# A change to a kernel

A Trainium2 kernel in raw Bass for eight cores. Each change is traced through the code before it is run; then its result is given, and at the end why.

## The inputs

From the reference program:

~~~python
D_MODEL = 1024
BATCH = 16
SEQ = 2048
DEPTH = 1
N_META = 16
POOL_WIDTH = 512
POOL_WINDOWS = (2, 4, 8, 16)
POOL_GROUP = POOL_WIDTH // len(POOL_WINDOWS)
HEAD_DIM = 64
N_HEADS = 8
N_KV_HEADS = 2
Q_PER_KV = N_HEADS // N_KV_HEADS
ATTN_WIDTH = N_HEADS * HEAD_DIM
KV_WIDTH = N_KV_HEADS * HEAD_DIM
WINDOW = 128
BLOCK = 128
ROT_DIM = HEAD_DIM // 4
ROPE_THETA = 500000.0
MIX_WIDTH = POOL_WIDTH + ATTN_WIDTH
IN_WIDTH = POOL_WIDTH + ATTN_WIDTH + 2 * KV_WIDTH
N_GROUPS = 4
EXPERTS_PER_GROUP = 4
N_EXPERTS = N_GROUPS * EXPERTS_PER_GROUP
TOP_K = 2
D_EXPERT = 256
EPS = 1e-6
NEG_INF = -1e30
kernel_name = "hymba_pool_swa_sink_hmoe"
def setup_inputs(seed: int = 0) -> dict:
    key = jax.random.key(seed)
    ks = jax.random.split(key, 20)
    f32 = jnp.float32
    n = lambda k, shape, s: jax.random.normal(k, shape, f32) * s
    return {
        "x": n(ks[0], (BATCH, SEQ, D_MODEL), 1.0),
        "meta_tokens": n(ks[1], (N_META, D_MODEL), 1.0),
        "attn_norm_gain": 1.0 + n(ks[2], (DEPTH, D_MODEL), 0.02),
        "w_in": n(ks[3], (DEPTH, D_MODEL, IN_WIDTH), D_MODEL ** -0.5),
        "w_pool": n(ks[4], (DEPTH, len(POOL_WINDOWS), POOL_GROUP, POOL_GROUP), POOL_GROUP ** -0.5),
        "pool_scale": 1.0 + n(ks[5], (DEPTH, POOL_WIDTH), 0.02),
        "q_norm_gain": 1.0 + n(ks[6], (DEPTH, HEAD_DIM), 0.02),
        "k_norm_gain": 1.0 + n(ks[7], (DEPTH, HEAD_DIM), 0.02),
        "attn_sinks": n(ks[8], (DEPTH, N_HEADS), 0.5),
        "w_out": n(ks[9], (DEPTH, MIX_WIDTH, D_MODEL), MIX_WIDTH ** -0.5),
        "ffn_norm_gain": 1.0 + n(ks[10], (DEPTH, D_MODEL), 0.02),
        "w_group_router": n(ks[11], (DEPTH, D_MODEL, N_GROUPS), D_MODEL ** -0.5),
        "w_expert_router": n(ks[12], (DEPTH, D_MODEL, N_EXPERTS), D_MODEL ** -0.5),
        "w_gate": n(ks[13], (DEPTH, N_EXPERTS, D_MODEL, D_EXPERT), D_MODEL ** -0.5),
        "w_up": n(ks[14], (DEPTH, N_EXPERTS, D_MODEL, D_EXPERT), D_MODEL ** -0.5),
        "w_down": n(ks[15], (DEPTH, N_EXPERTS, D_EXPERT, D_MODEL), D_EXPERT ** -0.5),
    }
~~~

## The kernel

This version passes the check below. Parts that the changes do not touch are left out, as marked.

~~~python
import math
import contextlib
import numpy as np
import concourse.bass as bass
import concourse.mybir as mybir
from concourse.bass_utils import run_bass_kernel_spmd
F32 = mybir.dt.float32
BF16 = mybir.dt.bfloat16
I32 = mybir.dt.int32
ALU = mybir.AluOpType
AF = mybir.ActivationFunctionType
AX = mybir.AxisListType
D = 1024
SEQ = 2048
NSEQ = 2
NT = 32
NE = 16
NTT = NSEQ * SEQ // 128
NCL = 24
NJ = (NSEQ * SEQ + NCL * 127) // 128
NLANE = 4
NMH = 6
SEGL = -(-NJ // NLANE)
MROW = 1552
CLA = (0, 0, 0, 1, 2, 2)
CLB = (1, 2, 3, 3, 3, 1)
WROW = 8 * 512 + 2 * 1024
POOLW = (2, 4, 8, 16)
EPS = 1e-6
THETA = 500000.0
INV_FREQ = [1.0 / (THETA ** (i / 8.0)) for i in range(8)]
class Op:
    __slots__ = ("eng", "fn", "r", "w", "dma", "deps", "sig", "sigval", "blk", "cost", "nb", "ps", "idx", "end", "known")
LAT = 180.0
LAT_SELF = 60.0
class PT:
    def __init__(self, name, banks):
        self.name, self.banks, self.base, self.left = name, banks, None, 0
        self.free_at = 0.0
        self.accs = []
class Tracker:
# ... lines 42 to 48 left out
        self.cnt = {}
# ... lines 50 to 54 left out
    def seg(self, slot, stage):
        if not self.noseg:
            self.cur = (slot, stage)
# ... lines 58 to 71 left out
    def sem(self, key):
        if key not in self.sems:
            self.sems[key] = self.stack.enter_context(self.nc.semaphore("s_" + key))
            self.cnt[key] = 0
        return self.sems[key]
    def op(self, eng, fn, r=(), w=(), dma=None, cost=300.0, nb=0.0, ps=()):
        o = Op()
        o.eng, o.fn, o.r, o.w, o.dma = eng, fn, tuple(r), tuple(w), dma
        o.deps, o.sig, o.sigval, o.blk = [], dma is not None, 0, self.blk
        o.cost, o.nb, o.ps, o.end, o.known = cost, nb, tuple(ps), None, None
        for p in o.ps:
            p.left += 1
        if self.cur is not None:
            self.step_ops.setdefault(self.cur, []).append(o)
        else:
            self.ops.append(o)
        return o
# ... lines 89 to 127 left out
        def ready(o):
            t = o.nb
            for d in o.deps:
                lat = (0.0 if o.eng == "pe" else LAT_SELF) if d.eng == o.eng and d.dma is None else LAT
                if d.end + lat > t:
                    t = d.end + lat
            return t
# ... lines 135 to 213 left out
    def flush(self, place=False):
# ... lines 215 to 251 left out
        with self.nc.Block() as blk:
            for eng in engs:
                def body(e, eng=eng):
                    dmakeys = []
                    for o in ops:
# ... lines 257 to 261 left out
                        if o.sig:
                            ins.then_inc(self.sems[o.dma or o.eng], 16 if o.dma else 1)
                        if o.dma and o.dma not in dmakeys:
                            dmakeys.append(o.dma)
                    know = self.know[eng]
                    for key in dmakeys:
                        if know.get(key, 0) < self.cnt[key]:
                            e.wait_ge(self.sems[key], self.cnt[key])
                            know[key] = self.cnt[key]
                getattr(blk, reg[eng])(body)
        self.blk += 1
def build_nc():
    nc = bass.Bass("TRN2", target_bir_lowering=False)
    dr = {}
    def din(name, shape):
        dr[name] = nc.dram_tensor(name, list(shape), F32, kind="ExternalInput").ap()
# ... lines 278 to 291 left out
    out = nc.dram_tensor("out", [NSEQ * SEQ, D], F32, kind="ExternalOutput").ap()
    mh = nc.dram_tensor("mh", [NSEQ * SEQ, MROW], F32, kind="Internal").ap()
    wscr = nc.dram_tensor("wscr", [NE * 128, WROW], BF16, kind="Internal").ap()
    with contextlib.ExitStack() as st:
        T = Tracker(nc, st)
        def sb(name, shape, dt=F32):
            return st.enter_context(nc.sbuf_tensor(name, list(shape), dt))
        ident = sb("ident", [128, 128], BF16)
        tri = sb("tri", [128, 128], BF16)
        ones128 = sb("ones128", [128, 128], BF16)
        Acum = sb("Acum", [128, NTT + 1, NCL], BF16)
        A24 = sb("A24", [128, NTT, NCL], BF16)
        OR = sb("OR", [128, NTT, 128], BF16)
        rkq = sb("rkq", [128, NTT])
        tokc = sb("tokc", [128, NTT], BF16)
        pio = sb("pio", [128, 1])
        def phase1():
            TPS = SEQ // 128
            with contextlib.ExitStack() as s1:
                def sb1(name, shape, dt=F32):
                    return s1.enter_context(nc.sbuf_tensor("p1_" + name, list(shape), dt))
                psum = s1.enter_context(nc.psum_tensor("p1_ps", [128, 4096], F32))
                def P(fn, r=(), w=(), cost=300.0, **kw):
                    return T.op("pool", fn, r=r, w=w, cost=cost, **kw)
                def V(fn, r=(), w=(), cost=300.0, **kw):
                    return T.op("dve", fn, r=r, w=w, cost=cost, **kw)
                def A(fn, r=(), w=(), cost=300.0, **kw):
                    return T.op("act", fn, r=r, w=w, cost=cost, **kw)
                def E(fn, r=(), w=(), cost=300.0, **kw):
                    return T.op("pe", fn, r=r, w=w, cost=cost, **kw)
                def load(dst, src, key, w, r=(), kb=64, nb=0.0, **kw):
                    T.op("sp", lambda e: e.dma_start(out=dst, in_=src, **kw), r=r, w=w, dma=key,
                         cost=2000.0 + kb * 5.0, nb=nb)
# ... lines 325 to 340 left out
                CG = sb1("CG", [128, 17, 10, 16])
                SG = sb1("SG", [128, 17, 10, 16])
# ... lines 343 to 346 left out
                LG = sb1("LG", [128, NTT, 20])
                RB = sb1("RB", [128, 4, 96])
                rkt = sb1("rkt", [128, 4, NCL])
                rkv = sb1("rkv", [128, 3, 4])
                rki = sb1("rki", [128, 4], I32)
                iori = sb1("iori", [128, 128], I32)
                iorf = sb1("iorf", [128, 128], BF16)
                pioi = sb1("pioi", [128, 1], I32)
                tokci = sb1("tokci", [128, NTT], I32)
                uring = [sb1("ur%d" % i, [128, 512], BF16) for i in range(3)]
                vring = [sb1("vr%d" % i, [128, 2, 65], BF16) for i in range(3)]
# ... lines 358 to 382 left out
                nps = [0]
                def pt(name, banks):
                    nps[0] += 1
                    p = PT("%s%d" % (name, nps[0]), banks)
                    return p, "ps_" + p.name
                def f32of(p, lo, hi):
                    return psum[:, p.base * 512 + lo:p.base * 512 + hi]
                def bf16of(p, lo, hi):
                    return psum[:, p.base * 512:(p.base + 1) * 512].bitcast(BF16)[:, lo:hi]
                sgi = [0]
                def stage(parts, cast, kb):
                    s_ = sgi[0] % 3
                    sgi[0] += 1
                    for j, (dst, src) in enumerate(parts):
                        ks = ["stg%d_%d" % (s_, i) for i in ((j,) if len(parts) == 2 else (0, 1))]
                        load(dst(stg[s_]), src, "L_stg%d_%d" % (s_, j), ks, kb=kb)
                    cast(stg[s_], ["stg%d_%d" % (s_, j) for j in range(2)])
                def xload(lt, nb=0.0):
                    s5 = (lt + 1) % 5
                    load(xt[s5][:], dr["x"][lt * 128:(lt + 1) * 128, :], "D_xt%d" % s5, ["xt%d" % s5], kb=512, nb=nb)
# ... lines 403 to 407 left out
                    def cast(t, ks, c=c):
                        A(lambda e: e.activation(out=win[:, c, :], in_=t[:, 0:1280], func=AF.Copy, scale=ag_t[:, c:c + 1]),
                          r=ks + ["ag_t"], w=["win%d" % c], cost=1340.0)
# ... lines 411 to 413 left out
                WIN = ["win%d" % c for c in range(8)]
# ... lines 415 to 486 left out
                for g, w_ in enumerate(POOLW):
# ... lines 488 to 506 left out
                    P(lambda e, ph=ph, w_=w_: e.affine_select(out=ph, in_=ph, pattern=[[-1, 16]], compare_op=ALU.is_ge,
                                                              fill=0.0, base=w_ - 17, channel_multiplier=1), r=[k3], w=[k3])
                    V(lambda e, g=g, ph=ph: e.tensor_copy(out=Pm[0:16, g, :], in_=ph[0:16, :]), r=[k3, "Pm"], w=["Pm"])
                H1SET = ["identf", "pf0", "pf1"] + ["pg%d" % g for g in range(4)] + ["ph%d" % g for g in range(4)]
                H1SET2 = ["ang", "tA", "tB", "angi", "sinT", "cosT", "nsinT", "mq", "mk"]
                P(lambda e: e.memset(ones128[:], 1.0), w=["ones128"])
                P(lambda e: e.memset(Acum[:, 0, :], 0.0), w=["Acum"])
                for i in range(NMH):
                    P(lambda e, i=i: e.memset(mhs[i][:, 1536:MROW], 0.0), w=["gate%d" % i], cost=100.0)
                P(lambda e: e.iota(iori[:], pattern=[[1, 128]], base=0, channel_multiplier=0), w=["iori"])
                P(lambda e: e.iota(pioi[:], pattern=[[0, 1]], base=0, channel_multiplier=1), w=["pioi"])
                P(lambda e: e.iota(tokci[:], pattern=[[1, NTT]], base=0, channel_multiplier=0), w=["tokci"])
                V(lambda e: e.tensor_copy(out=iorf[:], in_=iori[:]), r=["iori"], w=["iorf"])
                V(lambda e: e.tensor_copy(out=pio[:], in_=pioi[:]), r=["pioi"], w=["pio"])
                V(lambda e: e.tensor_copy(out=tokc[:], in_=tokci[:]), r=["tokci"], w=["tokc"])
                P(lambda e: e.memset(tri[:], 1.0), w=["tri"])
                P(lambda e: e.affine_select(out=tri[:], in_=tri[:], pattern=[[1, 128]], compare_op=ALU.is_gt,
                                            fill=0.0, base=0, channel_multiplier=-1), r=["tri"], w=["tri"])
                wop = mb
                wplb = xb[1][:, 0:512]
                wplT = xb[1][:, 512:1024]
                def fold_weights():
                    def cast(t, ks):
                        V(lambda e: e.tensor_copy(out=wplb, in_=t[:, 0:512]), r=ks, w=["xb1"], cost=500.0)
                    stage([(lambda t: t[:, 0:512].rearrange("p (g d) -> p g d", g=4), dr["w_pool"].rearrange("g c d -> c g d"))],
                          cast, 256)
                    p, kp = pt("wt", 1)
                    def tr(e):
                        for g in range(4):
                            ins = e.transpose(out=bf16of(p, g * 128, (g + 1) * 128), in_=wplb[:, g * 128:(g + 1) * 128], identity=ident[:])
                        return ins
                    E(tr, r=["xb1", "ident"], w=[kp], ps=[p], cost=400.0)
# ... lines 539 to 543 left out
                        def cast(t, ks, g=g):
                            A(lambda e: e.activation(out=wop[g % 2][:], in_=t[:, 0:1024], func=AF.Copy), r=ks, w=["mb%d" % (g % 2)],
                              cost=1050.0)
                        stage([(lambda t: t[:, 0:1024], dr["w_out"][g * 128:(g + 1) * 128, :])], cast, 512)
                        q, kq = pt("wf", 2)
                        def mm(e, g=g, q=q):
                            for nh in range(2):
                                ins = e.matmul(f32of(q, nh * 512, (nh + 1) * 512), lhsT=wplT[:, g * 128:(g + 1) * 128],
                                               rhs=wop[g % 2][:, nh * 512:(nh + 1) * 512], start=True, stop=True)
                            return ins
# ... lines 554 to 557 left out
                        def cast(t, ks, hl=hl):
                            A(lambda e: e.activation(out=woa[:, hl, :], in_=t[:, 0:1024], func=AF.Copy), r=ks, w=["woa%d" % hl],
                              cost=1050.0)
# ... lines 561 to 567 left out
                WOA = ["woa%d" % h for h in range(4)]
                def rstd_chain(src, n_inv, dst, kin, kout):
                    A(lambda e: e.activation(out=dst, in_=src, func=AF.Ln, scale=n_inv, bias=eps_t[:]),
                      r=[kin, "eps_t"], w=[kout], cost=300.0)
                    A(lambda e: e.activation(out=dst, in_=dst, func=AF.Exp, scale=-0.5), r=[kout], w=[kout], cost=200.0)
                def stageA(a, c, gt=None):
# ... lines 574 to 583 left out
                    def t1(e):
                        for k in range(8):
                            ins = e.transpose(out=bf16of(p, k * 128, (k + 1) * 128), in_=xb[s2][:, k * 128:(k + 1) * 128],
                                              identity=ident[:])
                        return ins
# ... lines 589 to 599 left out
                    qu, _ = pt("pu", 1)
                    def mm(lo, hi, dst):
                        def f(e):
                            for k in range(8):
                                ins = e.matmul(dst(), lhsT=xT[s2][:, k, :], rhs=win[:, k, lo:hi], start=(k == 0), stop=(k == 7))
                            return ins
                        return f
# ... lines 607 to 636 left out
                    def t2(e):
                        for b in range(5):
                            ins = e.transpose(out=bf16of(p2, b * 128, (b + 1) * 128), in_=qff[:, b * 128:(b + 1) * 128],
                                              identity=ident[:])
                        return ins
# ... lines 642 to 649 left out
                    else:
                        V(lambda e: e.tensor_copy(out=qkring[gt % 3][:], in_=bf16of(p2, 0, 640)), r=[kp2], w=["qkr%d" % (gt % 3)],
                          ps=[p2], cost=560.0)
                def stageB(a, gt, first):
                    s2 = a % 2
                    cur, prv = gt % 3, (gt - 1) % 3
                    p, kp = pt("mx", 1)
                    def pm(e):
                        for gp in range(4):
                            cs = slice(gp * 128, (gp + 1) * 128)
                            e.matmul(f32of(p, gp * 128, gp * 128 + 128), lhsT=uring[cur][:, cs], rhs=Pd[:, gp, :], start=True, stop=False)
                            ins = e.matmul(f32of(p, gp * 128, gp * 128 + 16), lhsT=(um if first else uring[prv])[:, cs],
                                           rhs=(Pm if first else Pp)[:, gp, :], start=False, stop=True)
                        return ins
# ... lines 664 to 668 left out
                    def score(keys, q):
                        def f(e):
                            for g in range(2):
                                pr = slice(g * 64, (g + 1) * 64)
                                ins = e.matmul(f32of(q, g * 512, (g + 1) * 512), lhsT=keys[pr, 512:640], rhs=qc[pr, 0:512],
                                               start=True, stop=True)
                            return ins
                        return f
# ... lines 677 to 706 left out
                    E(pv, r=rr, w=[kv, "yt%d" % s2], ps=[v], cost=1300.0)
                    def heads(lo, hi):
                        return psum[:, v.base * 512:(v.base + 2) * 512].rearrange("p (g x) -> p g x", g=2)[:, :, 0:260].rearrange(
                            "p g (b d) -> p g b d", b=4)[:, :, :, lo:hi]
# ... lines 711 to 719 left out
                    def ty(e):
                        for b in range(4):
                            ins = e.transpose(out=bf16of(t, b * 128, (b + 1) * 128), in_=yt[s2][:, b * 128:(b + 1) * 128],
                                              identity=ident[:])
                        return ins
# ... lines 725 to 755 left out
                    def t3(e):
                        for k in range(8):
                            ins = e.transpose(out=bf16of(q, k * 128, (k + 1) * 128), in_=mb[s6][:, k * 128:(k + 1) * 128],
                                              identity=ident[:])
                        return ins
# ... lines 761 to 765 left out
                    def rt_(e):
                        for k in range(8):
                            ins = e.matmul(f32of(u, 0, 20), lhsT=mTt[s2][:, k, :], rhs=wr[:, k, :], start=(k == 0), stop=(k == 7))
                        return ins
# ... lines 770 to 772 left out
                def route(g0, n):
                    R = RB[:, 0:n, :]
                    L = LG[:, g0:g0 + n, :]
                    gl = L[:, :, 0:4]
                    el = L[:, :, 4:20].rearrange("p t (g e) -> p t g e", g=4)
                    def c(lo, hi):
                        return R[:, :, lo:hi]
                    gmax, gsum, gprob = c(20, 21), c(22, 23), c(23, 24)
# ... lines 781 to 785 left out
                    LGK = ["LG%d" % i for i in range(g0, g0 + n)]
                    def RV(fn):
                        V(fn, r=[k] + LGK, w=[k], cost=230.0)
                    def TT(o, a, b, op):
                        RV(lambda e: e.tensor_tensor(out=o, in0=a, in1=b, op=op))
# ... lines 791 to 827 left out
                    def rk(e):
                        e.matmul(f32of(q, 0, n * NCL), lhsT=tri[:], rhs=An.rearrange("p t c -> p (t c)"), start=True, stop=False)
                        return e.matmul(f32of(q, 0, n * NCL), lhsT=ones128[:],
                                        rhs=Acum[:, g0:g0 + n, :].rearrange("p t c -> p (t c)"), start=False, stop=True)
# ... lines 832 to 854 left out
                    for i in range(n):
# ... lines 856 to 859 left out
                        T.op("sp", lambda e, s6=s6, r0=r0: e.dma_start(out=mh[r0:r0 + 128, :], in_=mhs[s6][:]),
                             r=["h1t%d" % s6, "mb%d" % s6, "gate%d" % s6], dma="S_mhs%d" % s6, cost=5500.0)
                def conv(k, nb):
                    r0, c0 = (k // 3) * 128, (k % 3) * 2048
                    T.op("pool", lambda e: e.dma_start(out=wscr[r0:r0 + 128, c0:c0 + 2048], in_=dr["w_exp"][r0:r0 + 128, c0:c0 + 2048]),
                         w=["wscr%d" % (k % 4)], dma="C_%d" % (k % 4), cost=6000.0, nb=nb)
                BATCH = {4: 0, 8: 4, 12: 8, 16: 12, 20: 16, 24: 20, 28: 24, 31: 28, 32: 31}
# ... lines 867 to 883 left out
        def experts():
            with contextlib.ExitStack() as s1:
                def sb1(name, shape, dt=F32):
                    return s1.enter_context(nc.sbuf_tensor("e_" + name, list(shape), dt))
                psum = s1.enter_context(nc.psum_tensor("e_ps", [128, 4096], F32))
                def P(fn, r=(), w=(), cost=300.0, **kw):
                    return T.op("pool", fn, r=r, w=w, cost=cost, **kw)
                def V(fn, r=(), w=(), cost=180.0, **kw):
                    return T.op("dve", fn, r=r, w=w, cost=cost, **kw)
                def A(fn, r=(), w=(), cost=300.0, **kw):
                    return T.op("act", fn, r=r, w=w, cost=cost, **kw)
                def E(fn, r=(), w=(), cost=300.0, **kw):
                    return T.op("pe", fn, r=r, w=w, cost=cost, **kw)
                NM, NY = 5, 3
                regs = {}
                def limit(e, v):
                    if v not in regs:
                        regs[v] = e.to_reg(v)
                    return dict(bounds_check=regs[v], oob_is_err=False)
                wbuf = [[sb1("w%s%d" % (n, i), [128, WROW], BF16) for i in range(NLANE)] for n in "ab"]
                mhb = [sb1("mhb%d" % i, [128, MROW]) for i in range(NM)]
                mTt = [sb1("mTt%d" % i, [128, 8, 128], BF16) for i in range(3)]
                sg = [sb1("sg%d" % i, [128, 2, 256]) for i in range(3)]
                hid = [sb1("hid%d" % i, [128, 2, 256], BF16) for i in range(3)]
                hidT = [sb1("hidT%d" % i, [128, 4, 128], BF16) for i in range(3)]
                ybuf = [sb1("ybuf%d" % i, [128, 1024]) for i in range(NY)]
                sc = sb1("sc", [128, 6, NCL])
                sci = sb1("sci", [128, NCL], I32)
                uio_i = sb1("uio_i", [128, NJ, NCL], I32)
                uio = sb1("uio", [128, NJ, NCL])
                ucmp = sb1("ucmp", [128, NJ, NCL])
                utmp = sb1("utmp", [128, NJ, NCL])
                dAB = [sb1("d" + n, [128, NCL]) for n in "AB"]
                ex = [sb1("ex" + n, [128, NJ + 1]) for n in "AB"]
                same = [sb1("same" + n, [128, NLANE * SEGL]) for n in "AB"]
                widx = [sb1("widx" + n, [128, NJ], I32) for n in "AB"]
                qm = sb1("qm", [128, NTT, NCL])
                qt = sb1("qt", [128, NTT])
                OQ = sb1("OQ", [128, NTT, NJ], BF16)
                OV = sb1("OV", [128, NTT, 2, NJ], BF16)
                p1 = sb1("p1", [128, 1])
                p2 = sb1("p2", [128, 1])
                tokf = sb1("tokf", [128, 2, NJ])
                toki = sb1("toki", [128, NJ], I32)
                nps = [0]
                def pt(name, banks):
                    nps[0] += 1
                    p = PT("%s%d" % (name, nps[0]), banks)
                    return p, "eps_" + p.name
                def f32of(p, lo, hi):
                    return psum[:, p.base * 512 + lo:p.base * 512 + hi]
                def bf16of(p, lo, hi):
                    return psum[:, p.base * 512:(p.base + 1) * 512].bitcast(BF16)[:, lo:hi]
                P(lambda e: e.iota(uio_i[:], pattern=[[1, NJ], [0, NCL]], base=0, channel_multiplier=0), w=["uio_i"], cost=1500.0)
                p, kp = pt("cn", 1)
                E(lambda e: e.matmul(f32of(p, 0, NCL), lhsT=ones128[:], rhs=Acum[:, NTT, :], start=True, stop=True), w=[kp], ps=[p])
                cnt, nuf, bse, pm = sc[:, 0, :], sc[:, 1, :], sc[:, 4, :], sc[:, 5, :]
                cum = [sc[:, 2, :], sc[:, 3, :]]
                k = "sc"
                def SV(fn, **kw):
                    V(fn, r=[k], w=[k], **kw)
                V(lambda e: e.tensor_scalar(out=cnt, in0=f32of(p, 0, NCL), scalar1=127.0, scalar2=1.0 / 128, op0=ALU.add, op1=ALU.mult),
                  r=[kp], w=[k], ps=[p])
                SV(lambda e: e.tensor_scalar(out=cnt, in0=cnt, scalar1=-0.499, scalar2=None, op0=ALU.add))
                V(lambda e: e.tensor_copy(out=sci[:], in_=cnt), r=[k], w=["sci"])
                V(lambda e: e.tensor_copy(out=nuf, in_=sci[:]), r=["sci"], w=[k])
                SV(lambda e: e.tensor_copy(out=cum[0], in_=nuf))
                src = 0
                for sh in (1, 2, 4, 8, 16):
                    a_, b_ = cum[src], cum[1 - src]
                    SV(lambda e, a_=a_, b_=b_, sh=sh: e.tensor_copy(out=b_[:, 0:sh], in_=a_[:, 0:sh]))
                    SV(lambda e, a_=a_, b_=b_, sh=sh: e.tensor_tensor(out=b_[:, sh:NCL], in0=a_[:, sh:NCL], in1=a_[:, 0:NCL - sh],
                                                                      op=ALU.add))
                    src = 1 - src
                cumu = cum[src]
                SV(lambda e: e.tensor_tensor(out=bse, in0=cumu, in1=nuf, op=ALU.subtract))
                V(lambda e: e.tensor_tensor(out=qm[:], in0=A24[:], in1=bse.unsqueeze(1).to_broadcast([128, NTT, NCL]), op=ALU.mult),
                  r=[k], w=["qm"], cost=900.0)
                V(lambda e: e.tensor_reduce(out=qt[:], in_=qm[:], axis=AX.X, op=ALU.add), r=["qm"], w=["qt"], cost=900.0)
                V(lambda e: e.tensor_tensor(out=qt[:], in0=qt[:], in1=rkq[:], op=ALU.add), r=["qt"], w=["qt"])
                V(lambda e: e.tensor_copy(out=uio[:], in_=uio_i[:]), r=["uio_i"], w=["uio"], cost=900.0)
                V(lambda e: e.tensor_scalar(out=p1[:], in0=pio[:], scalar1=1.0, scalar2=None, op0=ALU.add), w=["p1"])
                V(lambda e: e.tensor_scalar(out=p2[:], in0=pio[:], scalar1=float(NSEQ * SEQ + 1), scalar2=None, op0=ALU.add), w=["p2"])
                q, kq = pt("tt", 1)
                for h in range(2):
                    hs_ = slice(h * NTT // 2, (h + 1) * NTT // 2)
                    V(lambda e, hs_=hs_: e.tensor_tensor(
                        out=OQ[:, hs_, :], in0=uio[:, :, 0].unsqueeze(1).to_broadcast([128, NTT // 2, NJ]),
                        in1=qt[:, hs_].unsqueeze(2).to_broadcast([128, NTT // 2, NJ]), op=ALU.is_equal),
                      r=["uio", "qt"], w=["OQ%d" % h], cost=1000.0)
                    V(lambda e, hs_=hs_: e.tensor_scalar(out=OV[:, hs_, 0, :], in0=OQ[:, hs_, :], scalar1=p1[:], scalar2=None, op0=ALU.mult),
                      r=["OQ%d" % h, "p1"], w=["OVa%d" % h], cost=600.0)
                    V(lambda e, hs_=hs_: e.tensor_tensor(out=OV[:, hs_, 1, :], in0=OQ[:, hs_, :],
                                                         in1=tokc[:, hs_].unsqueeze(2).to_broadcast([128, NTT // 2, NJ]), op=ALU.mult),
                      r=["OQ%d" % h], w=["OVb%d" % h], cost=1000.0)
                    def tt(e, h=h):
                        for i in range(h * NTT // 2, (h + 1) * NTT // 2):
                            ins = e.matmul(f32of(q, 0, 2 * NJ), lhsT=OR[:, i, :], rhs=OV[:, i, :, :].rearrange("p a b -> p (a b)"),
                                           start=(i == 0), stop=(i == NTT - 1))
                        return ins
                    E(tt, r=["OVa%d" % h, "OVb%d" % h], w=[kq], ps=[q], cost=2000.0)
                V(lambda e: e.tensor_scalar(out=tokf[:, 0, :], in0=f32of(q, 0, NJ), scalar1=0.0, scalar2=p2[:], op0=ALU.is_equal,
                                            op1=ALU.mult), r=[kq, "p2"], w=["tokf0"], ps=[q])
                V(lambda e: e.tensor_tensor(out=tokf[:, 0, :], in0=f32of(q, 0, NJ), in1=tokf[:, 0, :], op=ALU.add), r=[kq, "tokf0"],
                  w=["tokf0"], ps=[q])
                V(lambda e: e.tensor_scalar(out=tokf[:, 1, :], in0=f32of(q, NJ, 2 * NJ), scalar1=128.0, scalar2=-1.0, op0=ALU.mult,
                                            op1=ALU.add), r=[kq], w=["tokf1"], ps=[q])
                V(lambda e: e.tensor_tensor(out=tokf[:, 0, :], in0=tokf[:, 0, :], in1=tokf[:, 1, :], op=ALU.add), r=["tokf0", "tokf1"],
                  w=["tokf0"])
                V(lambda e: e.tensor_copy(out=toki[:], in_=tokf[:, 0, :]), r=["tokf0"], w=["toki"])
                V(lambda e: e.tensor_tensor(out=ucmp[:], in0=cumu.unsqueeze(1).to_broadcast([128, NJ, NCL]), in1=uio[:], op=ALU.is_le),
                  r=[k, "uio"], w=["ucmp"], cost=1500.0)
                for x, (cl, d, ex_, sm, wi) in enumerate(zip((CLA, CLB), dAB, ex, same, widx)):
                    kx = "x%d" % x
                    seq = [4 * (c // 6) + cl[c % 6] for c in range(NCL)]
                    seq.append(seq[-1])
                    for c in range(NCL):
                        P(lambda e, c=c, d=d, v=float(seq[c + 1] - seq[c]): e.memset(d[:, c:c + 1], v), w=["d%d_%d" % (x, c)], cost=60.0)
                    V(lambda e, d=d: e.tensor_tensor(out=utmp[:], in0=ucmp[:], in1=d[:].unsqueeze(1).to_broadcast([128, NJ, NCL]),
                                                     op=ALU.mult), r=["ucmp"] + ["d%d_%d" % (x, c) for c in range(NCL)], w=["utmp"],
                      cost=1500.0)
                    V(lambda e, ex_=ex_: e.tensor_reduce(out=ex_[:, 0:NJ], in_=utmp[:], axis=AX.X, op=ALU.add), r=["utmp"], w=[kx + "e"],
                      cost=1500.0)
                    P(lambda e, sm=sm: e.memset(sm[:], 0.0), w=[kx + "s"], cost=100.0)
                    for l in range(NLANE):
                        lo, hi = l * SEGL, min((l + 1) * SEGL, NJ)
                        V(lambda e, sm=sm, ex_=ex_, lo=lo, hi=hi: e.tensor_tensor(
                            out=sm[:, lo + 1:hi], in0=ex_[:, lo + 1:hi], in1=ex_[:, lo:hi - 1], op=ALU.is_equal),
                          r=[kx + "e", kx + "s"], w=[kx + "s"], cost=100.0)
                    V(lambda e, ex_=ex_, s0=128.0 * seq[0]: e.tensor_scalar(
                        out=ex_[:, 0:NJ], in0=ex_[:, 0:NJ], scalar1=128.0, scalar2=pio[:], op0=ALU.mult, op1=ALU.add),
                      r=[kx + "e", kx + "s"], w=[kx + "e"])
                    V(lambda e, ex_=ex_, s0=128.0 * seq[0]: e.tensor_scalar(
                        out=ex_[:, 0:NJ], in0=ex_[:, 0:NJ], scalar1=s0, scalar2=None, op0=ALU.add), r=[kx + "e"], w=[kx + "e"])
                    V(lambda e, ex_=ex_, sm=sm: e.scalar_tensor_tensor(
                        out=ex_[:, 0:NJ], in0=sm[:, 0:NJ], scalar=65536.0, in1=ex_[:, 0:NJ], op0=ALU.mult, op1=ALU.add),
                      r=[kx + "e", kx + "s"], w=[kx + "e"])
                    V(lambda e, ex_=ex_, wi=wi: e.tensor_copy(out=wi[:], in_=ex_[:, 0:NJ]), r=[kx + "e"], w=["widx%d" % x])
                for i in range(NM):
                    A(lambda e, i=i: e.activation(out=mhb[i][:], in_=uio[:].rearrange("p a b -> p (a b)")[:, 0:1].to_broadcast([128, MROW]),
                                                  func=AF.Copy, scale=0.0), r=["uio"], w=["mhb%d" % i], cost=1500.0)
                def tile(n, t):
                    l, sm, s3, sy = t // SEGL, n % NM, n % 3, n % NY
                    kw = ["w%d_%d" % (x, l) for x in range(2)]
                    wt = [wbuf[x][l] for x in range(2)]
                    first = t % SEGL == 0
                    for x in range(2):
                        T.op("pool", lambda e, x=x: e.indirect_dma_start(
                            out=wt[x][:, :], out_offset=None, in_=wscr,
                            in_offset=bass.IndirectOffsetOnAxis(ap=widx[x][:, t:t + 1], axis=0), **({} if first else limit(e, NE * 128 - 1))),
                            r=["widx%d" % x], w=[kw[x]], dma="G_w%d_%d" % (x, l), cost=8000.0)
                    km = "mhb%d" % sm
                    T.op("pool", lambda e: e.indirect_dma_start(
                        out=mhb[sm][:, :], out_offset=None, in_=mh,
                        in_offset=bass.IndirectOffsetOnAxis(ap=toki[:, t:t + 1], axis=0),
                        **limit(e, NSEQ * SEQ - 1)), r=["toki"], w=[km], dma="G_mhb%d" % sm, cost=6000.0)
                    mbv = mhb[sm][:, 0:512].bitcast(BF16)
                    p, kp = pt("tm", 1)
                    def tr(e):
                        for k in range(8):
                            ins = e.transpose(out=bf16of(p, k * 128, (k + 1) * 128), in_=mbv[:, k * 128:(k + 1) * 128], identity=ident[:])
                        return ins
                    E(tr, r=[km], w=[kp], ps=[p], cost=600.0)
                    kmt = "mTt%d" % s3
                    V(lambda e: e.tensor_copy(out=mTt[s3][:].rearrange("p k t -> p (k t)"), in_=bf16of(p, 0, 1024)), r=[kp], w=[kmt],
# ... lines 1049 to 1051 left out
                        def gu(e, x=x, g=g):
                            for k in range(8):
                                ins = e.matmul(f32of(g, 0, 512), lhsT=mTt[s3][:, k, :], rhs=wt[x][:, k * 512:(k + 1) * 512],
                                               start=(k == 0), stop=(k == 7))
                            return ins
# ... lines 1057 to 1064 left out
                    def th(e):
                        for x in range(2):
                            for fc in range(2):
                                ins = e.transpose(out=bf16of(q, (2 * x + fc) * 128, (2 * x + fc + 1) * 128),
                                                  in_=hid[s3][:, x, fc * 128:(fc + 1) * 128], identity=ident[:])
                        return ins
# ... lines 1071 to 1075 left out
                    def dn(e):
                        for nh in range(2):
                            for c in range(4):
                                lo = 4096 + (c % 2) * 1024 + nh * 512
                                ins = e.matmul(f32of(y, nh * 512, (nh + 1) * 512), lhsT=hidT[s3][:, c, :], rhs=wt[c // 2][:, lo:lo + 512],
                                               start=(c == 0), stop=(c == 3))
                        return ins
# ... lines 1083 to 1100 left out
_NC_CACHE = {}
def kernel(x, meta_tokens, attn_norm_gain, w_in, w_pool, pool_scale, q_norm_gain, k_norm_gain,
# ... lines 1103 to 1105 left out
    B = x.shape[0]
# ... lines 1107 to 1144 left out
    return np.concatenate(outs, axis=0)
~~~

## The check

Each version is built for the chip and then run in the instruction-level simulator with its race detector on. The run must end, and the outputs must be finite and agree with the reference within bounds. A version can fail by a data race, a semaphore race, a deadlock, NaN or inf, wrong values, a read of memory that it has not written, or a refusal by the build. The simulator fills memory that was never written with NaN and refuses most reads of bytes that still belong to an earlier tile. The race detector takes semaphore waits and drains, with what follows from them, as order. Queue order serves between TensorE's matmuls and transposes, except in the row-tile case below; on another engine it does not order a compute instruction's write after an earlier compute instruction's read, whatever the distance. It also counts as data races, when nothing orders them, two engines on one PSUM bank and 32-partition quadrant, reads included; two matmuls from different row tiles of one tiling mode into one bank and quadrant; and two Pool instructions in which different Q7 cores both read or both write the same 16 partitions, the cores being counted from each operand's start partition. A wait on an engine's compute instruction covers its earlier compute instructions. Most reads of SBUF or PSUM bytes last written under another tensor's name are refused, padding included.

## Change 1, to the kernel above

~~~diff
--- before.py
+++ after.py
@@ -18,7 +18,7 @@
 NTT = NSEQ * SEQ // 128
 NCL = 24
 NJ = (NSEQ * SEQ + NCL * 127) // 128
-NLANE = 4
+NLANE = 3
 NMH = 6
 SEGL = -(-NJ // NLANE)
 MROW = 1552
@@ -305,6 +305,11 @@
         rkq = sb("rkq", [128, NTT])
         tokc = sb("tokc", [128, NTT], BF16)
         pio = sb("pio", [128, 1])
+        dAB = sb("dAB", [128, 2, NCL])
+        lmask = sb("lmask", [128, 2, NJ])
+        triu = sb("triu", [128, 2, NCL], BF16)
+        ioj = sb("ioj", [128, NJ], BF16)
+        p12 = sb("p12", [128, 2])
         def phase1():
             TPS = SEQ // 128
             with contextlib.ExitStack() as s1:
@@ -347,6 +352,8 @@
                 LG = sb1("LG", [128, NTT, 20])
                 RB = sb1("RB", [128, 4, 96])
                 rkt = sb1("rkt", [128, 4, NCL])
+                ioji = sb1("ioji", [128, NJ], I32)
+                trf = sb1("trf", [128, 2, NCL])
                 rkv = sb1("rkv", [128, 3, 4])
                 rki = sb1("rki", [128, 4], I32)
                 iori = sb1("iori", [128, 128], I32)
@@ -519,6 +526,24 @@
                 V(lambda e: e.tensor_copy(out=iorf[:], in_=iori[:]), r=["iori"], w=["iorf"])
                 V(lambda e: e.tensor_copy(out=pio[:], in_=pioi[:]), r=["pioi"], w=["pio"])
                 V(lambda e: e.tensor_copy(out=tokc[:], in_=tokci[:]), r=["tokci"], w=["tokc"])
+                for x, cl in enumerate((CLA, CLB)):
+                    seq = [4 * (c // 6) + cl[c % 6] for c in range(NCL)]
+                    seq.append(seq[-1])
+                    for c in range(NCL):
+                        P(lambda e, x=x, c=c, v=float(seq[c + 1] - seq[c]): e.memset(dAB[:, x, c:c + 1], v), w=["dAB"], cost=80.0)
+                P(lambda e: e.memset(lmask[:], 65536.0), w=["lmask"], cost=150.0)
+                for l in range(NLANE):
+                    P(lambda e, l=l: e.memset(lmask[:, :, l * SEGL:l * SEGL + 1], 0.0), r=["lmask"], w=["lmask"], cost=80.0)
+                P(lambda e: e.memset(trf[:], 1.0), w=["trf"], cost=100.0)
+                for x in range(2):
+                    P(lambda e, x=x: e.affine_select(out=trf[:, x, :], in_=trf[:, x, :], pattern=[[1, NCL]], compare_op=ALU.is_ge,
+                                                     fill=0.0, base=-x, channel_multiplier=-1), r=["trf"], w=["trf"], cost=150.0)
+                V(lambda e: e.tensor_copy(out=triu[:], in_=trf[:]), r=["trf"], w=["triu"])
+                P(lambda e: e.iota(ioji[:], pattern=[[1, NJ]], base=0, channel_multiplier=0), w=["ioji"], cost=200.0)
+                V(lambda e: e.tensor_copy(out=ioj[:], in_=ioji[:]), r=["ioji"], w=["ioj"])
+                V(lambda e: e.tensor_scalar(out=p12[:, 0:1], in0=pio[:], scalar1=1.0, scalar2=None, op0=ALU.add), r=["pio"], w=["p12"])
+                V(lambda e: e.tensor_scalar(out=p12[:, 1:2], in0=pio[:], scalar1=float(NSEQ * SEQ + 1), scalar2=None, op0=ALU.add),
+                  r=["pio"], w=["p12"])
                 P(lambda e: e.memset(tri[:], 1.0), w=["tri"])
                 P(lambda e: e.affine_select(out=tri[:], in_=tri[:], pattern=[[1, 128]], compare_op=ALU.is_gt,
                                             fill=0.0, base=0, channel_multiplier=-1), r=["tri"], w=["tri"])
@@ -907,22 +932,20 @@
                 hid = [sb1("hid%d" % i, [128, 2, 256], BF16) for i in range(3)]
                 hidT = [sb1("hidT%d" % i, [128, 4, 128], BF16) for i in range(3)]
                 ybuf = [sb1("ybuf%d" % i, [128, 1024]) for i in range(NY)]
-                sc = sb1("sc", [128, 6, NCL])
-                sci = sb1("sci", [128, NCL], I32)
-                uio_i = sb1("uio_i", [128, NJ, NCL], I32)
-                uio = sb1("uio", [128, NJ, NCL])
-                ucmp = sb1("ucmp", [128, NJ, NCL])
-                utmp = sb1("utmp", [128, NJ, NCL])
-                dAB = [sb1("d" + n, [128, NCL]) for n in "AB"]
-                ex = [sb1("ex" + n, [128, NJ + 1]) for n in "AB"]
-                same = [sb1("same" + n, [128, NLANE * SEGL]) for n in "AB"]
-                widx = [sb1("widx" + n, [128, NJ], I32) for n in "AB"]
+                nt = sb1("nt", [128, 3])
+                nti = sb1("nti", [128, 1], I32)
+                cu = sb1("cu", [128, 2, NCL])
+                pm = sb1("pm", [128, 3, NCL])
+                exp_ = sb1("exp_", [128, 2])
+                dia = sb1("dia", [128, 2, 128], BF16)
+                ex = sb1("ex", [128, 2, NJ])
+                sm = sb1("sm", [128, 2, NJ])
+                widx = sb1("widx", [128, 2, NJ], I32)
                 qm = sb1("qm", [128, NTT, NCL])
                 qt = sb1("qt", [128, NTT])
+                qtb = sb1("qtb", [128, NTT], BF16)
                 OQ = sb1("OQ", [128, NTT, NJ], BF16)
                 OV = sb1("OV", [128, NTT, 2, NJ], BF16)
-                p1 = sb1("p1", [128, 1])
-                p2 = sb1("p2", [128, 1])
                 tokf = sb1("tokf", [128, 2, NJ])
                 toki = sb1("toki", [128, NJ], I32)
                 nps = [0]
@@ -934,56 +957,70 @@
                     return psum[:, p.base * 512 + lo:p.base * 512 + hi]
                 def bf16of(p, lo, hi):
                     return psum[:, p.base * 512:(p.base + 1) * 512].bitcast(BF16)[:, lo:hi]
-                P(lambda e: e.iota(uio_i[:], pattern=[[1, NJ], [0, NCL]], base=0, channel_multiplier=0), w=["uio_i"], cost=1500.0)
                 p, kp = pt("cn", 1)
-                E(lambda e: e.matmul(f32of(p, 0, NCL), lhsT=ones128[:], rhs=Acum[:, NTT, :], start=True, stop=True), w=[kp], ps=[p])
-                cnt, nuf, bse, pm = sc[:, 0, :], sc[:, 1, :], sc[:, 4, :], sc[:, 5, :]
-                cum = [sc[:, 2, :], sc[:, 3, :]]
-                k = "sc"
-                def SV(fn, **kw):
-                    V(fn, r=[k], w=[k], **kw)
-                V(lambda e: e.tensor_scalar(out=cnt, in0=f32of(p, 0, NCL), scalar1=127.0, scalar2=1.0 / 128, op0=ALU.add, op1=ALU.mult),
-                  r=[kp], w=[k], ps=[p])
-                SV(lambda e: e.tensor_scalar(out=cnt, in0=cnt, scalar1=-0.499, scalar2=None, op0=ALU.add))
-                V(lambda e: e.tensor_copy(out=sci[:], in_=cnt), r=[k], w=["sci"])
-                V(lambda e: e.tensor_copy(out=nuf, in_=sci[:]), r=["sci"], w=[k])
-                SV(lambda e: e.tensor_copy(out=cum[0], in_=nuf))
-                src = 0
-                for sh in (1, 2, 4, 8, 16):
-                    a_, b_ = cum[src], cum[1 - src]
-                    SV(lambda e, a_=a_, b_=b_, sh=sh: e.tensor_copy(out=b_[:, 0:sh], in_=a_[:, 0:sh]))
-                    SV(lambda e, a_=a_, b_=b_, sh=sh: e.tensor_tensor(out=b_[:, sh:NCL], in0=a_[:, sh:NCL], in1=a_[:, 0:NCL - sh],
-                                                                      op=ALU.add))
-                    src = 1 - src
-                cumu = cum[src]
-                SV(lambda e: e.tensor_tensor(out=bse, in0=cumu, in1=nuf, op=ALU.subtract))
-                V(lambda e: e.tensor_tensor(out=qm[:], in0=A24[:], in1=bse.unsqueeze(1).to_broadcast([128, NTT, NCL]), op=ALU.mult),
-                  r=[k], w=["qm"], cost=900.0)
-                V(lambda e: e.tensor_reduce(out=qt[:], in_=qm[:], axis=AX.X, op=ALU.add), r=["qm"], w=["qt"], cost=900.0)
-                V(lambda e: e.tensor_tensor(out=qt[:], in0=qt[:], in1=rkq[:], op=ALU.add), r=["qt"], w=["qt"])
-                V(lambda e: e.tensor_copy(out=uio[:], in_=uio_i[:]), r=["uio_i"], w=["uio"], cost=900.0)
-                V(lambda e: e.tensor_scalar(out=p1[:], in0=pio[:], scalar1=1.0, scalar2=None, op0=ALU.add), w=["p1"])
-                V(lambda e: e.tensor_scalar(out=p2[:], in0=pio[:], scalar1=float(NSEQ * SEQ + 1), scalar2=None, op0=ALU.add), w=["p2"])
+                E(lambda e: e.matmul(f32of(p, 0, 1)[0:NCL, :], lhsT=Acum[:, NTT, :], rhs=ones128[:, 0:1], start=True, stop=True),
+                  w=[kp], ps=[p], cost=150.0)
+                k = "nt"
+                C = slice(0, NCL)
+                V(lambda e: e.tensor_scalar(out=nt[C, 0:1], in0=f32of(p, 0, 1)[C, :], scalar1=127.0, scalar2=1.0 / 128, op0=ALU.add,
+                                            op1=ALU.mult), r=[kp], w=[k], ps=[p])
+                V(lambda e: e.tensor_scalar(out=nt[C, 1:2], in0=nt[C, 0:1], scalar1=-0.499, scalar2=None, op0=ALU.add), r=[k], w=[k])
+                V(lambda e: e.tensor_copy(out=nti[C, :], in_=nt[C, 1:2]), r=[k], w=["nti"])
+                V(lambda e: e.tensor_copy(out=nt[C, 2:3], in_=nti[C, :]), r=["nti"], w=[k])
+                nb = dia[C, 0, :]
+                V(lambda e: e.tensor_copy(out=nb, in_=nt[C, 2:3].to_broadcast([NCL, 128])), r=[k], w=["dia0"])
+                c_, kc = pt("cu", 1)
+                E(lambda e: e.matmul(f32of(c_, 0, 2 * NCL), lhsT=nb, rhs=triu[C, :, :].rearrange("p a b -> p (a b)"), start=True, stop=True),
+                  r=["dia0"], w=[kc], ps=[c_], cost=150.0)
+                V(lambda e: e.tensor_copy(out=cu[:].rearrange("p a b -> p (a b)"), in_=f32of(c_, 0, 2 * NCL)), r=[kc], w=["cu"], ps=[c_])
+                V(lambda e: e.tensor_scalar(out=pm[:, 0, :], in0=cu[:, 0, :], scalar1=pio[:], scalar2=None, op0=ALU.is_le), r=["cu"], w=["pm"])
+                V(lambda e: e.tensor_tensor(out=pm[:, 1:3, :], in0=pm[:, 0, :].unsqueeze(1).to_broadcast([128, 2, NCL]), in1=dAB[:],
+                                            op=ALU.mult), r=["pm"], w=["pm"])
+                V(lambda e: e.tensor_reduce(out=exp_[:], in_=pm[:, 1:3, :], axis=AX.X, op=ALU.add), r=["pm"], w=["exp_"])
+                w_, kw_ = pt("we", 1)
+                for x in range(2):
+                    V(lambda e, x=x: e.tensor_scalar(out=dia[:, x, :], in0=ident[:], scalar1=exp_[:, x:x + 1], scalar2=None, op0=ALU.mult),
+                      r=["exp_"], w=["dia%d" % x])
+                def we(e):
+                    for x in range(2):
+                        ins = e.matmul(f32of(w_, x * NJ, (x + 1) * NJ), lhsT=ones128[:], rhs=dia[:, x, 0:NJ], start=True, stop=True)
+                    return ins
+                E(we, r=["dia0", "dia1"], w=[kw_], ps=[w_], cost=200.0)
+                V(lambda e: e.tensor_copy(out=ex[:].rearrange("p a b -> p (a b)"), in_=f32of(w_, 0, 2 * NJ)), r=[kw_], w=["ex"], ps=[w_])
+                P(lambda e: e.memset(sm[:], 0.0), w=["sm"], cost=200.0)
+                V(lambda e: e.tensor_tensor(out=sm[:, :, 1:NJ], in0=ex[:, :, 1:NJ], in1=ex[:, :, 0:NJ - 1], op=ALU.is_equal),
+                  r=["ex", "sm"], w=["sm"])
+                V(lambda e: e.tensor_tensor(out=sm[:], in0=sm[:], in1=lmask[:], op=ALU.mult), r=["sm"], w=["sm"])
+                V(lambda e: e.tensor_scalar(out=ex[:], in0=ex[:], scalar1=128.0, scalar2=pio[:], op0=ALU.mult, op1=ALU.add),
+                  r=["ex", "sm"], w=["ex"])
+                V(lambda e: e.tensor_scalar(out=ex[:, 1, :], in0=ex[:, 1, :], scalar1=128.0 * CLB[0], scalar2=None, op0=ALU.add),
+                  r=["ex"], w=["ex"])
+                V(lambda e: e.tensor_tensor(out=ex[:], in0=ex[:], in1=sm[:], op=ALU.add), r=["ex", "sm"], w=["ex"])
+                V(lambda e: e.tensor_copy(out=widx[:], in_=ex[:]), r=["ex"], w=["widx"])
+                V(lambda e: e.tensor_tensor(out=qm[:], in0=A24[:], in1=cu[:, 1, :].unsqueeze(1).to_broadcast([128, NTT, NCL]), op=ALU.mult),
+                  r=["cu"], w=["qm"], cost=950.0)
+                V(lambda e: e.tensor_reduce(out=qt[:], in_=qm[:], axis=AX.X, op=ALU.add), r=["qm"], w=["qt"], cost=950.0)
+                V(lambda e: e.tensor_tensor(out=qtb[:], in0=qt[:], in1=rkq[:], op=ALU.add), r=["qt"], w=["qtb"])
                 q, kq = pt("tt", 1)
                 for h in range(2):
                     hs_ = slice(h * NTT // 2, (h + 1) * NTT // 2)
                     V(lambda e, hs_=hs_: e.tensor_tensor(
-                        out=OQ[:, hs_, :], in0=uio[:, :, 0].unsqueeze(1).to_broadcast([128, NTT // 2, NJ]),
-                        in1=qt[:, hs_].unsqueeze(2).to_broadcast([128, NTT // 2, NJ]), op=ALU.is_equal),
-                      r=["uio", "qt"], w=["OQ%d" % h], cost=1000.0)
-                    V(lambda e, hs_=hs_: e.tensor_scalar(out=OV[:, hs_, 0, :], in0=OQ[:, hs_, :], scalar1=p1[:], scalar2=None, op0=ALU.mult),
-                      r=["OQ%d" % h, "p1"], w=["OVa%d" % h], cost=600.0)
+                        out=OQ[:, hs_, :], in0=ioj[:].unsqueeze(1).to_broadcast([128, NTT // 2, NJ]),
+                        in1=qtb[:, hs_].unsqueeze(2).to_broadcast([128, NTT // 2, NJ]), op=ALU.is_equal),
+                      r=["qtb"], w=["OQ%d" % h], cost=1070.0)
+                    V(lambda e, hs_=hs_: e.tensor_scalar(out=OV[:, hs_, 0, :], in0=OQ[:, hs_, :], scalar1=p12[:, 0:1], scalar2=None,
+                                                         op0=ALU.mult), r=["OQ%d" % h], w=["OVa%d" % h], cost=450.0)
                     V(lambda e, hs_=hs_: e.tensor_tensor(out=OV[:, hs_, 1, :], in0=OQ[:, hs_, :],
                                                          in1=tokc[:, hs_].unsqueeze(2).to_broadcast([128, NTT // 2, NJ]), op=ALU.mult),
-                      r=["OQ%d" % h], w=["OVb%d" % h], cost=1000.0)
+                      r=["OQ%d" % h], w=["OVb%d" % h], cost=1070.0)
                     def tt(e, h=h):
                         for i in range(h * NTT // 2, (h + 1) * NTT // 2):
                             ins = e.matmul(f32of(q, 0, 2 * NJ), lhsT=OR[:, i, :], rhs=OV[:, i, :, :].rearrange("p a b -> p (a b)"),
                                            start=(i == 0), stop=(i == NTT - 1))
                         return ins
                     E(tt, r=["OVa%d" % h, "OVb%d" % h], w=[kq], ps=[q], cost=2000.0)
-                V(lambda e: e.tensor_scalar(out=tokf[:, 0, :], in0=f32of(q, 0, NJ), scalar1=0.0, scalar2=p2[:], op0=ALU.is_equal,
-                                            op1=ALU.mult), r=[kq, "p2"], w=["tokf0"], ps=[q])
+                V(lambda e: e.tensor_scalar(out=tokf[:, 0, :], in0=f32of(q, 0, NJ), scalar1=0.0, scalar2=p12[:, 1:2], op0=ALU.is_equal,
+                                            op1=ALU.mult), r=[kq], w=["tokf0"], ps=[q])
                 V(lambda e: e.tensor_tensor(out=tokf[:, 0, :], in0=f32of(q, 0, NJ), in1=tokf[:, 0, :], op=ALU.add), r=[kq, "tokf0"],
                   w=["tokf0"], ps=[q])
                 V(lambda e: e.tensor_scalar(out=tokf[:, 1, :], in0=f32of(q, NJ, 2 * NJ), scalar1=128.0, scalar2=-1.0, op0=ALU.mult,
@@ -991,37 +1028,8 @@
                 V(lambda e: e.tensor_tensor(out=tokf[:, 0, :], in0=tokf[:, 0, :], in1=tokf[:, 1, :], op=ALU.add), r=["tokf0", "tokf1"],
                   w=["tokf0"])
                 V(lambda e: e.tensor_copy(out=toki[:], in_=tokf[:, 0, :]), r=["tokf0"], w=["toki"])
-                V(lambda e: e.tensor_tensor(out=ucmp[:], in0=cumu.unsqueeze(1).to_broadcast([128, NJ, NCL]), in1=uio[:], op=ALU.is_le),
-                  r=[k, "uio"], w=["ucmp"], cost=1500.0)
-                for x, (cl, d, ex_, sm, wi) in enumerate(zip((CLA, CLB), dAB, ex, same, widx)):
-                    kx = "x%d" % x
-                    seq = [4 * (c // 6) + cl[c % 6] for c in range(NCL)]
-                    seq.append(seq[-1])
-                    for c in range(NCL):
-                        P(lambda e, c=c, d=d, v=float(seq[c + 1] - seq[c]): e.memset(d[:, c:c + 1], v), w=["d%d_%d" % (x, c)], cost=60.0)
-                    V(lambda e, d=d: e.tensor_tensor(out=utmp[:], in0=ucmp[:], in1=d[:].unsqueeze(1).to_broadcast([128, NJ, NCL]),
-                                                     op=ALU.mult), r=["ucmp"] + ["d%d_%d" % (x, c) for c in range(NCL)], w=["utmp"],
-                      cost=1500.0)
-                    V(lambda e, ex_=ex_: e.tensor_reduce(out=ex_[:, 0:NJ], in_=utmp[:], axis=AX.X, op=ALU.add), r=["utmp"], w=[kx + "e"],
-                      cost=1500.0)
-                    P(lambda e, sm=sm: e.memset(sm[:], 0.0), w=[kx + "s"], cost=100.0)
-                    for l in range(NLANE):
-                        lo, hi = l * SEGL, min((l + 1) * SEGL, NJ)
-                        V(lambda e, sm=sm, ex_=ex_, lo=lo, hi=hi: e.tensor_tensor(
-                            out=sm[:, lo + 1:hi], in0=ex_[:, lo + 1:hi], in1=ex_[:, lo:hi - 1], op=ALU.is_equal),
-                          r=[kx + "e", kx + "s"], w=[kx + "s"], cost=100.0)
-                    V(lambda e, ex_=ex_, s0=128.0 * seq[0]: e.tensor_scalar(
-                        out=ex_[:, 0:NJ], in0=ex_[:, 0:NJ], scalar1=128.0, scalar2=pio[:], op0=ALU.mult, op1=ALU.add),
-                      r=[kx + "e", kx + "s"], w=[kx + "e"])
-                    V(lambda e, ex_=ex_, s0=128.0 * seq[0]: e.tensor_scalar(
-                        out=ex_[:, 0:NJ], in0=ex_[:, 0:NJ], scalar1=s0, scalar2=None, op0=ALU.add), r=[kx + "e"], w=[kx + "e"])
-                    V(lambda e, ex_=ex_, sm=sm: e.scalar_tensor_tensor(
-                        out=ex_[:, 0:NJ], in0=sm[:, 0:NJ], scalar=65536.0, in1=ex_[:, 0:NJ], op0=ALU.mult, op1=ALU.add),
-                      r=[kx + "e", kx + "s"], w=[kx + "e"])
-                    V(lambda e, ex_=ex_, wi=wi: e.tensor_copy(out=wi[:], in_=ex_[:, 0:NJ]), r=[kx + "e"], w=["widx%d" % x])
                 for i in range(NM):
-                    A(lambda e, i=i: e.activation(out=mhb[i][:], in_=uio[:].rearrange("p a b -> p (a b)")[:, 0:1].to_broadcast([128, MROW]),
-                                                  func=AF.Copy, scale=0.0), r=["uio"], w=["mhb%d" % i], cost=1500.0)
+                    P(lambda e, i=i: e.memset(mhb[i][:], 0.0), w=["mhb%d" % i], cost=1300.0)
                 def tile(n, t):
                     l, sm, s3, sy = t // SEGL, n % NM, n % 3, n % NY
                     kw = ["w%d_%d" % (x, l) for x in range(2)]
@@ -1030,8 +1038,8 @@
                     for x in range(2):
                         T.op("pool", lambda e, x=x: e.indirect_dma_start(
                             out=wt[x][:, :], out_offset=None, in_=wscr,
-                            in_offset=bass.IndirectOffsetOnAxis(ap=widx[x][:, t:t + 1], axis=0), **({} if first else limit(e, NE * 128 - 1))),
-                            r=["widx%d" % x], w=[kw[x]], dma="G_w%d_%d" % (x, l), cost=8000.0)
+                            in_offset=bass.IndirectOffsetOnAxis(ap=widx[:, x, t:t + 1], axis=0), **({} if first else limit(e, NE * 128 - 1))),
+                            r=["widx"], w=[kw[x]], dma="G_w%d_%d" % (x, l), cost=8000.0)
                     km = "mhb%d" % sm
                     T.op("pool", lambda e: e.indirect_dma_start(
                         out=mhb[sm][:, :], out_offset=None, in_=mh,
~~~

### Trace

1. The hunks, in order.
 - `NLANE` goes from 4 to 3. This moves `SEGL`, `wbuf`, and the `w%d_%d` and `G_w%d_%d` keys.
 - Persistent SBUF gains `dAB`, `lmask`, `triu`, `ioj`, `p12`. Phase 1 gains `ioji` and `trf`.
 - Phase 1 fills them with Pool memsets, iota and `affine_select`, and Vector copies and adds.
 - `experts` drops `sc`, `sci`, `uio*`, `ucmp`, `utmp`, `same`, `p1`, `p2`. It gains `nt`, `nti`, `cu`, `pm`, `exp_`, `dia`, `sm`, `qtb`, and 3-D `ex` and `widx`.
 - The prefix sum and the tile-to-expert map now use matmuls in the PSUM tiles `cn`, `cu`, `we`.
 - `OQ`, `OV` and `tokf` read `ioj`, `qtb` and `p12`.
 - The initial zeroing of `mhb` moves from ACT to Pool.
 - The weight gather indexes `widx[:, x, t:t + 1]` under the key `widx`.

2. Lanes. NJ = (4096 + 3048)//128 = 55, so SEGL was 14 and is now 19. The lanes are 0–18, 19–37 and 38–54. `first` holds at t = 0, 19, 38, and `l = t // SEGL` gives 0, 1, 2, inside `wbuf`. The loop calling `tile` is left out. Four lanes of 14 already covered 56 places for 55 tiles; three lanes of 19 cover 57. How that loop skips the surplus is not printed. Reuse of a lane buffer is named by `w=[kw[x]]`, so a gather carries the same key as the matmuls that read it.

3. Mask and skipping. `lmask` is 65536 except at columns 0, 19, 38. Does every lane's first tile load unconditionally? There `sm` becomes 0, so the index is expert*128 + p, at most 2047, and no bound is passed. At t = 20 with an unchanged expert, the index is 65536 or more and above the bound 2047, so the row is skipped and the lane keeps its weights. At t = 19 the comparison with t = 18 is cancelled by the mask. The old code left those columns zero through `lo + 1`. Same result.

4. Space. `wbuf` loses 2 x 6144 x 2 = 24576 bytes per partition, far more than `experts` gains. Phase 1 grows by 192 + 440 + 96 + 110 + 8 + 220 + 192 = 1258 bytes. Its total cannot be formed from the printed lines. Growth is small.

5. `triu`. The kept condition is c - p - x >= 0 on `trf[:, x, :]`. For x = 0, row p = 2 keeps c = 2..23, an inclusive sum. For x = 1 it keeps c = 3..23, an exclusive sum. Each Pool rewrite lists `trf` in r and w, and the bf16 copy reads `trf`. The values are 0 and 1, exact.

6. Counts. The `cn` matmul has lhsT [128, 24] and rhs [128, 1], and writes PSUM partitions 0–23, column 0. The next reader is `f32of(p, 0, 1)[C, :]`, exactly those partitions, with `r=[kp]`. `nt[C, 0:1]`, `nt[C, 1:2]`, `nti[C, :]` and `nt[C, 2:3]` are each written before they are read, linked by `nt` and `nti`. The arithmetic is the old +127, /128, -0.499, integer conversion. For a count of 128 it gives 1.9922 - 0.499 = 1.493, so 1; for 129 it gives 2 - 0.499 = 1.501, so 2 under the old rounding.

7. Prefix matmul. `nb` fills `dia[0:24, 0, :]` with small integers, exact in bf16. It is K = 24, M = 128, N = 48, both operands starting at partition 0. Output [m, x, c] is the sum over p of nt[p]*triu[p, x, c], the same on all m. Are unwritten rows 24–127 of `dia` read here? No: `nb` and `triu[C]` both stop at 24.

8. Tile-to-expert map. Partition p plays tile j: `pm[:, 0, c] = cu <= pio`. This equals the old `cumu <= uio` at j = p. Multiplying by `dAB` and reducing gives the sum of expert steps passed. For list B, seq starts 1, 2, 3, 3, 3, 1, 5; the deltas are 1, 1, 0, 0, -2, 4. At j = 0 with a nonempty first class the sum is 0, and `128.0 * CLB[0]` adds the base expert 1. List A starts at 0, needing no addition. The 24th delta is 0, since `seq.append(seq[-1])`.

9. Diagonal broadcast. `dia[:, x, :] = ident * exp_[p, x]` has one nonzero entry per column, an integer at most 15 in size. `ones128` as lhsT sums the partitions, so column j holds exp_[j] everywhere. Does overwriting `dia[:, 0, :]` race with the prefix matmul? That matmul names `r=["dia0"]` and the write names `w=["dia0"]`. It also follows by data: matmul, `cu`, `pm`, `exp_`, then the write. The two `we` matmuls use columns 0–54 and 55–109 of one bank, both full-row. The Trainium skill's PSUM page says that a starting matmul clears written bits, not data, and the first group is already complete.

10. Index arithmetic. The is_equal reads `ex` before scaling; the scaling lists `["ex", "sm"]` and follows. `sm` column 0 comes from the Pool memset, keyed. The final sum is at most 65536 + 2047, exact in fp32. `widx` is written whole, and the gather takes a [128, 1] slice of it with `r=["widx"]`.

11. Token slots. `bse` was cumu - nuf; `cu[:, 1, :]` is that exclusive sum. `qtb` is bf16: are tile numbers rounded? The old test was an exact equality with integers 0..54, and integers below 256 are exact in bf16; `ioj` is as well. `p12` stays fp32, so 4097 + p is exact.

12. Reads without keys. `dAB`, `lmask`, `triu`, `ioj` and `p12` are read in `experts` with no r entry, and their writers are phase 1 Pool and Vector operations. What orders them? They sit like `pio`, `A24` and `Acum`, whose phase 1 writes are also read unkeyed; `flush` closes a `nc.Block()` per batch. The flush calls are in left-out lines, but phase 1 frees its stack before `experts` allocates over it, which needs that same boundary. `pio` is written before both `p12` adds, keyed.

13. `mhb`. Pool memsets write all 1552 columns, then a Pool-issued gather writes the same buffer. Queue order alone would not suffice, but both carry `w=["mhb%d"]`. The scheduler charges `LAT_SELF` for same-engine dependencies other than PE; wait emission in `flush` and `body` is partly left out. In-place `tri` memset and select already need such a wait. The Trainium skill's GPSIMD page requires a semaphore when different Q7 cores are involved; the memset starts at partition 0 and its key provides the dependency. Padding rows therefore keep zeros in a buffer's first tile.

14. Closures and names. The phase 1 loops bind x, c, v, l by default arguments. In `experts`, `p`, `c_`, `w_`, `q`, `nb` and `sm` are late-bound and assigned once in the printed lines; the `p`, `sm` and `q` inside `tile` are locals. Removed names `uio`, `sc` and `p1` have no printed reader left.

15. Weighing. No printed line produces a fault. The riskiest new access is the reuse of `dia[:, 0, :]`, closed by the `dia0` keys and the data chain. Residual risk is the unseen tile loop with three lanes and the small phase 1 growth. The forecast is a pass.

Verdict before the run: it passes the check (chance of passing: 88 in 100).

### Result

The version passed the check. It also gave the right result on a Trainium2 chip.

## Why change 1 passed

A near version failed with a data race:

~~~text
PsumBankConflict: PSUM bank conflict (core 0): DVE READ(e_ps) and the earlier Activation READ(e_ps) both use PSUM bank 2, partitions 0-31, and nothing orders them: the earlier instruction is Activation instruction #560 and engine DVE is only synchronized with Activation instructions through #559.
Prior Instruction I-11071 : ACT Activation out=[dt.float32@e_sm_set:[[110, 128], [1, 110]]] in=[dt.float32@e_ps_set+1024:[[4096, 128], [1, 110]], 0, 0, 0] func=ActivationFunctionType.Copy  update:S[s_act]++1
Current Instruction I-10496 : DVE TensorCopy out=[dt.float32@e_ex_set:[[110, 128], [1, 110]]] in=[dt.float32@e_ps_set+1024:[[4096, 128], [1, 110]]]  update:S[s_dve]++1
~~~

From that version to this one:

~~~diff
--- before.py
+++ after.py
@@ -988,6 +988,5 @@
                 E(we, r=["dia0", "dia1"], w=[kw_], ps=[w_], cost=200.0)
                 V(lambda e: e.tensor_copy(out=ex[:].rearrange("p a b -> p (a b)"), in_=f32of(w_, 0, 2 * NJ)), r=[kw_], w=["ex"], ps=[w_])
-                A(lambda e: e.activation(out=sm[:].rearrange("p a b -> p (a b)"), in_=f32of(w_, 0, 2 * NJ), func=AF.Copy, scale=0.0), r=[kw_],
-                  w=["sm"], ps=[w_], cost=250.0)
+                P(lambda e: e.memset(sm[:], 0.0), w=["sm"], cost=200.0)
                 V(lambda e: e.tensor_tensor(out=sm[:, :, 1:NJ], in0=ex[:, :, 1:NJ], in1=ex[:, :, 0:NJ - 1], op=ALU.is_equal),
                   r=["ex", "sm"], w=["sm"])
~~~

The place most easily broken is the PSUM tile `we`. Its consumer is `V(lambda e: e.tensor_copy(out=ex[:]..., in_=f32of(w_, 0, 2 * NJ)), r=[kw_], ...)`. Here that is the only engine reading it: `sm` is zeroed by `P(lambda e: e.memset(sm[:], 0.0), w=["sm"], cost=200.0)`, a Pool write to SBUF. The following `is_equal` names `ex` and `sm` and so depends on both writers.

The near version zeroed `sm` by an ACT Copy with `scale=0.0` from the same `f32of(w_, 0, 2 * NJ)`. The message names the pair: the ACT read into `e_sm` and the DVE TensorCopy into `e_ex`, both at `e_ps` +1024, 110 columns. 1024/512 is bank 2. ACT was #560; DVE was synchronized only through #559. Both ops read `kw_` and write different keys, so nothing printed orders them. The `sm` dependency binds only the later `is_equal`.

The deciding rule is in the message and in the Trainium skill's PSUM page: two engines may not use one bank and 32-partition quadrant at once, reads included. The page measured ScalarE and VectorE reads together raising `PSUM_COLLISION`, with mostly wrong data, so the near version would likely be harmed on a chip (not run). The passing version gave the right result on a chip.

The trace in hindsight. The pass rested on steps 3 and 5 to 11, which follow the index arithmetic through the new matmuls; their numbers recount correctly, as do the 24576 and 1258 bytes of step 4. The trace missed one real risk: steps 9 and 10 never ask which engines read the `we` bank, and step 15 ranks `dia` riskiest instead. Steps 2, 12 and 13 rest on left-out lines: the loop calling `tile`, the flush calls, the wait emission. Step 14 also guesses that `q` is local to `tile`, since its assignment is not printed. The result settles the space doubt of step 4, the three-lane loop and the unkeyed reads under the check.

To carry over. When a change adds or moves a reader of a PSUM tile, list every engine that reads that bank and quadrant and find what orders each pair, since shared read keys alone showed no order here.
